# A change to a kernel

A Trainium2 kernel in raw Bass. Each change is traced through the code before it is run; then its result is given, and at the end why.

## The inputs

From the reference program:

~~~python
D_MODEL = 1024
BATCH = 1
SEQ = 1024
DEPTH = 1
DEC_BATCH = 8
DEC_SEQ = 4
PAST_LEN = 8192
PAGE_SIZE = 128
D_A = D_MODEL // 2
H_A = 4
DK = D_A // H_A
DV = D_A // H_A
D_B = D_MODEL - D_A
POOL_WINDOWS = (2, 4, 8, 16)
POOL_GROUP = D_B // len(POOL_WINDOWS)
POOL_HIST = max(POOL_WINDOWS) - 1
D_MIX = D_A + D_B
D_IN = 4 * D_A + D_B
CHUNK = 64
N_EXPERTS = 32
TOP_K = 4
D_FF = 1024
SWIGLU_LIMIT = 7.0
SWIGLU_ALPHA = 1.702
EPS = 1e-6
kernel_name = "hymba_hgrn2_pool_moe_adaln_step"
_drawn_inputs = setup_inputs
def setup_inputs(seed: int = 0) -> dict:
    key = jax.random.key(seed)
    ks = jax.random.split(key, 24)
    f32 = jnp.float32
    nrm = lambda k, shp, s: jax.random.normal(k, shp, f32) * s
    return {
        "x_prompt": nrm(ks[0], (BATCH, SEQ, D_MODEL), 1.0),
        "x_sample": nrm(ks[1], (DEC_BATCH, DEC_SEQ, D_MODEL), 1.0),
        "state_hgrn": nrm(ks[2], (DEPTH, DEC_BATCH, H_A, DK, DV), 0.5),
        "state_pool": nrm(ks[3], (DEPTH, DEC_BATCH, POOL_HIST, D_B), 1.0),
        "c_prompt": nrm(ks[4], (BATCH, D_MODEL), 1.0),
        "c_sample": nrm(ks[5], (DEC_BATCH, D_MODEL), 1.0),
        "w_ada": nrm(ks[6], (DEPTH, D_MODEL, 6 * D_MODEL), 0.5 * D_MODEL ** -0.5),
        "b_ada": nrm(ks[7], (DEPTH, 6 * D_MODEL), 0.02),
        "norm1": 1.0 + nrm(ks[8], (DEPTH, D_MODEL), 0.02),
        "norm2": 1.0 + nrm(ks[9], (DEPTH, D_MODEL), 0.02),
        "w_in": nrm(ks[10], (DEPTH, D_MODEL, D_IN), D_MODEL ** -0.5),
        "lower_bounds": nrm(ks[11], (DEPTH + 1, D_A), 0.5),
        "hgrn_norm": 1.0 + nrm(ks[12], (DEPTH, H_A, DV), 0.02),
        "w_pool": nrm(ks[13], (DEPTH, len(POOL_WINDOWS), POOL_GROUP, POOL_GROUP), POOL_GROUP ** -0.5),
        "pool_scale": 1.0 + nrm(ks[14], (DEPTH, D_B), 0.1),
        "w_out": nrm(ks[15], (DEPTH, D_MIX, D_MODEL), D_MIX ** -0.5),
        "w_router": nrm(ks[16], (DEPTH, D_MODEL, N_EXPERTS), D_MODEL ** -0.5),
        "b_router": nrm(ks[17], (DEPTH, N_EXPERTS), 0.01),
        "w_gu": nrm(ks[18], (DEPTH, N_EXPERTS, D_MODEL, 2 * D_FF), D_MODEL ** -0.5),
        "b_gu": nrm(ks[19], (DEPTH, N_EXPERTS, 2 * D_FF), 0.02),
        "w_down": nrm(ks[20], (DEPTH, N_EXPERTS, D_FF, D_MODEL), D_FF ** -0.5),
        "b_down": nrm(ks[21], (DEPTH, N_EXPERTS, D_MODEL), 0.02),
        "final_norm": 1.0 + nrm(ks[22], (D_MODEL,), 0.02),
    }
def setup_inputs(seed=0):
    import zlib
    import numpy as np
    out = dict(_drawn_inputs(seed))
    spreads = {}
    factors = {'norm1': 3.156,
     'norm2': 3.0,
     'hgrn_norm': 5.531,
     'b_router': 20.056,
     'b_gu': 8.0,
     'b_down': 42.403,
     'final_norm': 7.897}
    for name, (base, spread) in spreads.items():
        noise = np.random.default_rng([zlib.crc32(name.encode()), seed]).standard_normal(out[name].shape)
        drawn = base * np.exp(spread * noise) if base else spread * noise
        out[name] = __import__('jax').numpy.asarray(drawn.astype(out[name].dtype))
    for name, factor in factors.items():
        out[name] = (out[name] * factor).astype(out[name].dtype)
    return out
~~~

## The kernel

This version passes the check below. Parts that the changes do not touch are left out, as marked.

~~~python
from contextlib import ExitStack
import concourse.bass as bass
from concourse import mybir
F32 = mybir.dt.float32
F32R = mybir.dt.float32r
I32 = mybir.dt.int32
U32 = mybir.dt.uint32
ALU = mybir.AluOpType
ACT = mybir.ActivationFunctionType
AX = mybir.AxisListType.X
P = 128
D = 1024
KT = D // P
# ... lines 14 to 18 left out
NTOK = 1024
NB, TS = 8, 4
NS = NB * TS
TILES = NTOK // P
NT = NTOK + NS
NC = 1 + NB
MODS = 6
SH1, SC1, G1, SH2, SC2, G2 = range(MODS)
E = 32
TOPK = 4
FF = 1024
FT = FF // P
# ... lines 31 to 42 stand in the diff
    def __init__(self, nc, phase):
        super().__init__()
        self.nc, self.phase = nc, phase
    def __missing__(self, name):
        self[name] = self.nc.alloc_semaphore(f"{self.phase}_{name}")
        return self[name]
    def clear(self):
        self.nc.clear_and_free_semaphores(list(self.values()))
        self.nc.all_engine_barrier()
def first_tile(t):
    return isinstance(t, int) and t == 0
def modulation(nc, a, scratch):
    NP = MODS * D // 512
    BUF = 3
    s = Signals(nc, "ada")
    with ExitStack() as ctx:
        def sb(name, shape, dt=F32):
            return ctx.enter_context(nc.sbuf_tensor(name, shape, dt))
        wada = [sb(f"wada{j}", [P, KT, 512]) for j in range(BUF)]
# ... lines 62 to 64 left out
        sig = sb("sig", [NC, D])
        ident = sb("identa", [P, P])
        cT = sb("cT", [P, KT * NC])
        blank = sb("blank", [P, SLOTS // P, 2], I32)
        pt = ctx.enter_context(nc.psum_tensor("pt", [P, 512], F32))
# ... lines 70 to 73 left out
        def _(sp):
            sp.dma_start(c9[0:1, :], a["c_prompt"]).then_inc(s["c_in"], 16)
            sp.dma_start(c9[1:NC, :], a["c_sample"]).then_inc(s["c_in"], 16)
            with sp.Fori(0, NP // BUF) as i:
                for j in range(BUF):
# ... lines 79 to 82 left out
                    sp.dma_start(bada[j][:, :], a["b_ada"][0:1, cols].broadcast_to([NC, 512])).then_inc(s[f"b_in{j}"], 16)
        @block.gpsimd
        def _(pool):
            pool.memset(ident[:, :], 0.0).then_inc(s["ident0"], 1)
            pool.wait_ge(s["ident0"], 1)
            pool.affine_select(out=ident[:, :], in_=ident[:, :], compare_op=ALU.not_equal, fill=1.0,
                               base=0, pattern=[[-1, P]], channel_multiplier=1).then_inc(s["ident"], 1)
            pool.memset(blank[:, :, 0], 0)
            pool.iota(blank[:, :, 1], [[1, SLOTS // P]], base=NT * TOPK, channel_multiplier=SLOTS // P).then_inc(s["blank"], 1)
            pool.wait_ge(s["blank"], 1)
            pool.dma_start(scratch["slots"].rearrange("(p n) c -> p n c", p=P), blank[:, :, :]).then_inc(s["list_out"], 16)
# ... lines 94 to 139 left out
def mixing(nc, a, scratch, out, keep):
    s = Signals(nc, "mix")
    with ExitStack() as ctx:
        def sb(name, shape, dt=F32):
            return ctx.enter_context(nc.sbuf_tensor(name, shape, dt))
        probs, pdense = keep["probs"], keep["pdense"]
        ident = keep["ident"]
# ... lines 147 to 200 left out
        im = {n: sb("im_" + n, [P, E]) for n in ("m", "t", "cum", "le", "lem", "hot")}
        ic = sb("ic", [P, 16])
        tab_f = sb("tab_f", [ITEMS + 1, 3], I32)
# ... lines 204 to 208 left out
        pA, pB, pQ, pF, pV, pI, pG, pW = (ctx.enter_context(nc.psum_tensor(n, [P, 512], F32))
# ... lines 210 to 249 left out
                sp.sem_inc(s["met"], 1)
# ... lines 251 to 286 left out
        def pe_tile(pe, t, T, G, blocks, sample):
# ... lines 288 to 294 left out
            for half, bank in enumerate((pA, pB)):
                pe.wait_ge(s["h1"], 2 * t + half + 1)
                for c in range(4):
                    kt = half * 4 + c
# ... lines 299 to 366 left out
            else:
# ... lines 368 to 378 left out
                for j in range(NB):
                    bank = (pG, pF)[j % 2]
# ... lines 381 to 401 left out
            for half, bank in enumerate((pA, pB)):
                pe.wait_ge(s["h2"], 2 * t + half + 1)
                for c in range(4):
                    kt = half * 4 + c
# ... lines 406 to 531 left out
            dve.sem_inc(s["met"], 1)
# ... lines 533 to 570 left out
        def dve_tile(dve, t, T, G, blocks, sample):
# ... lines 572 to 608 left out
                dve.sem_inc(s["met"], 1)
# ... lines 610 to 644 left out
            if sample:
                for j in range(NB):
                    dve.wait_ge(s["S_s_mm"], j + 1)
                    bank = (pG, pF)[j % 2]
                    for m in range(H):
                        c = m * NS + j * TS + TS - 1
                        dve.scalar_tensor_tensor(out=S0[:, j, m, :], in0=S0[:, j, m, :], scalar=eb[:, c:c + 1],
                                                 in1=bank[:, m * P:(m + 1) * P], op0=ALU.mult, op1=ALU.add).then_inc(s["S_s"], 1)
            for j, bank in enumerate((pW, pQ)):
                dve.wait_ge(s["out_mm"], 2 * t + j + 1)
                cut = slice(j * 512, (j + 1) * 512)
                dve.tensor_tensor(h[0:T, cut], bank[0:T, :], gate1[0:T, cut], ALU.mult).then_inc(s["gated"], 1)
# ... lines 657 to 661 left out
            for half in range(2):
                cut = slice(half * 512, (half + 1) * 512)
                dve.scalar_tensor_tensor(out=h[0:T, cut], in0=x[0:T, cut], scalar=rs[0:T, 1:2], in1=mul2[0:T, cut], op0=ALU.mult, op1=ALU.mult).then_inc(s["h20"], 1)
                dve.wait_ge(s["h20"], 2 * t + half + 1)
                dve.tensor_tensor(h[0:T, cut], h[0:T, cut], add2[0:T, cut], ALU.add).then_inc(s["h2"], 1)
# ... lines 667 to 669 left out
        def _(dve):
            dve.sem_inc(s["h2_out"], 16)
            dve.sem_inc(s["slotc_free"], 1)
            dve.wait_ge(s["cnt"], 1)
# ... lines 674 to 680 left out
            dve.tensor_tensor(lbd[:, :], cols[:, 0:H], cols[:, H:2 * H], ALU.subtract).then_inc(s["lbd"], 1)
            dve.wait_ge(s["lb"], 1)
            dve.tensor_scalar(oml[:, :], lb[:, :], -1.0, 1.0, ALU.mult, ALU.add)
            dve.wait_ge(s["rows_in"], 16 * 9)
            dve.scalar_tensor_tensor(out=mul1[:, :], in0=mul1[:, :], scalar=1.0, in1=x[:, :], op0=ALU.add, op1=ALU.mult)
            dve.scalar_tensor_tensor(out=mul2[:, :], in0=mul2[:, :], scalar=1.0, in1=h[:, :], op0=ALU.add, op1=ALU.mult).then_inc(s["x_free"], 1)
# ... lines 687 to 689 left out
            with dve.Fori(1, TILES) as t:
                dve_tile(dve, t, P, P, BLOCKS, False)
            dve.wait_ge(s["rows_s"], 16 * (2 + 5 * NB))
            dve.scalar_tensor_tensor(out=mul1[0:NS, :], in0=mul1[0:NS, :], scalar=1.0, in1=x[0:NS, :], op0=ALU.add, op1=ALU.mult)
            dve.scalar_tensor_tensor(out=mul2[0:NS, :], in0=mul2[0:NS, :], scalar=1.0, in1=h[0:NS, :], op0=ALU.add, op1=ALU.mult).then_inc(s["rows_s_set"], 1)
            dve.wait_ge(s["rows_s_set"], 1)
            dve.memset(A[0:NS, 0:H * NS], 0.0)
            dve_tile(dve, TILES, NS, TS, BLOCKS_S, True)
            dve_route(dve, TILES, NS)
            M = ITEMS + 1
            dve.wait_ge(s["rank_used"], TILES + 1)
            cnt = pos
            dve.wait_ge(s["slotc"], TILES + 1)
            dve.tensor_tensor(cnt[:, :], slot0[:, :], region0[:, :], ALU.subtract).then_inc(s["im0"], 1)
# ... lines 704 to 711 stand in the diff
                step += 1
                dve.wait_ge(s["im0"], step)
            dve.tensor_tensor_scan(im["cum"][:, :], ones[:, 0:E], im["m"][:, :], 0.0, ALU.mult, ALU.add).then_inc(s["im1"], 1)
            dve.wait_ge(s["im1"], 1)
            dve.tensor_scalar(im["le"][0:M, :], im["cum"][0:M, :], iota_p[0:M, 0:1], None, ALU.is_le).then_inc(s["im1"], 1)
            dve.wait_ge(s["im1"], 2)
            dve.tensor_reduce(ic[0:M, 0:1], im["le"][0:M, :], AX, ALU.add)
            dve.tensor_tensor(im["lem"][0:M, :], im["le"][0:M, :], im["m"][0:M, :], ALU.mult).then_inc(s["im1"], 1)
            dve.wait_ge(s["im1"], 3)
            dve.tensor_reduce(ic[0:M, 1:2], im["lem"][0:M, :], AX, ALU.add)
            dve.tensor_scalar(im["hot"][0:M, :], iota_e[0:M, :], ic[0:M, 0:1], None, ALU.is_equal).then_inc(s["im1"], 1)
            dve.wait_ge(s["im1"], 4)
            dve.tensor_tensor(ic[0:M, 2:3], iota_p[0:M, 0:1], ic[0:M, 1:2], ALU.subtract)
            dve.tensor_tensor(im["hot"][0:M, :], im["hot"][0:M, :], cnt[0:M, :], ALU.mult).then_inc(s["im1"], 1)
            dve.wait_ge(s["im1"], 5)
            dve.tensor_reduce(ic[0:M, 3:4], im["hot"][0:M, :], AX, ALU.add)
            dve.tensor_scalar(ic[0:M, 4:5], ic[0:M, 2:3], float(ITEM), None, ALU.mult).then_inc(s["im1"], 1)
            dve.wait_ge(s["im1"], 6)
# ... lines 730 to 750 stand in the diff
            pool.sem_inc(s["met"], 1)
            for c in range(TOPK):
                pool.indirect_dma_start(scratch["slots"][:, :], bass.IndirectOffsetOnAxis(ap=slotc[0:T, c:c + 1], axis=0),
                                        entry[0:T, c, :], None).then_inc(s["listed"], 16)
        def pool_listed(pool, t):
            pool.wait_ge(s["listed"], 64 * t + 64)
            pool.sem_inc(s["slotc_free"], 1)
        def pool_tile(pool, t, T, G, blocks, sample):
            done = t + 1
            n = H * T
            if not first_tile(t):
                pool_route(pool, t - 1, P)
            pool.wait_ge(s["f"], done)
            pool.sem_inc(s["met"], 1)
            pool.tensor_scalar(k[:, 0:n], f[:, 0:n], -1.0, 1.0, ALU.mult, ALU.add).then_inc(s["k"], 1)
# ... lines 766 to 781 left out
            src = vxs if sample else vx[:, :, :].unsqueeze(2)
# ... lines 783 to 786 left out
            for g, w in enumerate(WINDOWS):
                sh = w // 2
                nw = width - sh
                dst = bufs[g % 2][:, 0:(H - g) * nb * nw].rearrange("p (h b t) -> p h b t", b=nb, t=nw)
# ... lines 791 to 793 left out
                pool.tensor_tensor(dst, c[:, :, :, sh:width], c[:, :, :, 0:nw], ALU.add).then_inc(s["win"], 1)
# ... lines 795 to 797 left out
                pool.tensor_tensor(d_out, dst[:, 0, :, nw - tt:nw], ic_v, ALU.mult).then_inc(s["mean"], 1)
                cur, width = dst, nw
            pool.wait_ge(s["mean"], 4 * t + 4)
            pool.tensor_tensor(pw1[:, 0:n].rearrange("p (h b t) -> p h b t", h=H, b=nb), wd[:, 0:n].rearrange("p (h b t) -> p h b t", h=H, b=nb),
                               src[:, :, :, HIST:HIST + tt], ALU.subtract).then_inc(s["pool_d"], 1)
            if not sample:
                pool.wait_ge(s["pool_d"], done)
                pool.sem_inc(s["met"], 1)
# ... lines 806 to 827 left out
        def _(pool):
# ... lines 829 to 873 left out
            pool.tensor_scalar(slot0[:, :], iota_e[:, :], float(REGION), 0.0, ALU.mult, ALU.add)
            pool.tensor_scalar(region0[:, :], iota_e[:, :], float(REGION), 0.0, ALU.mult, ALU.add)
            for g, w in enumerate(WINDOWS):
                last = pool.tensor_scalar(icnt[:, g, :], wd[:, 0:P], float(w), 1.0, ALU.min, ALU.mult)
            last.then_inc(s["cnt"], 1)
            pool.wait_ge(s["icnt_r"], 1)
            pool.engine_nop().then_inc(s["consts"], 1)
            pool.sem_inc(s["carried"], 1)
            def prompt_tile(t):
                pool_tile(pool, t, P, P, BLOCKS, False)
                pool.tensor_copy(vx[:, :, 0:HIST], vx[:, :, P:P + HIST]).then_inc(s["carried"], 1)
            prompt_tile(0)
            with pool.Fori(1, TILES) as t:
                prompt_tile(t)
            pool_tile(pool, TILES, NS, TS, BLOCKS_S, True)
            pool_route(pool, TILES, NS)
            pool.wait_ge(s["listed"], 64 * (TILES + 1))
# ... lines 891 to 1234 stand in the diff
        def sb(name, shape, dt=F32):
            return ctx.enter_context(nc.sbuf_tensor(name, shape, dt))
        def two(name, shape, dt=F32):
            return [sb(f"{name}{j}", shape, dt) for j in range(2)]
        s = Signals(nc, "cmb")
        probs, pdense, ident = keep["probs"], keep["pdense"], keep["ident"]
        gate2, gate2_s, fnorm = sb("gate2", [P, D]), sb("gate2_s", [NS, D]), sb("fnorm", [P, D])
        bdown = sb("bdown", [E, D])
        eps = sb("epsc", [P, 1])
        pr, pd, pT = two("pr", [P, TOPK]), two("pd", [P, E]), two("pT", [E, P])
        yk = two("yk", [P, TOPK, D])
        x1, acc, res, sq = two("x1c", [P, D]), two("acc", [P, D]), two("res", [P, D]), sb("sq", [P, D])
# ... lines 1247 to 1251 left out
        def all_tiles(eng, body, T_last=NS):
            with eng.Fori(0, PAIRS) as i:
                for u in range(2):
                    body(i, u, P, i * 2 + u, False)
# ... lines 1256 to 1273 left out
        def _(sp):
            sp.dma_start(gate2[:, :], scratch["mod"][0:1, G2 * D:].broadcast_to([P, D])).then_inc(s["rows"], 16)
            for j in range(NB):
                sp.dma_start(gate2_s[j * TS:(j + 1) * TS, :], scratch["mod"][1 + j:2 + j, G2 * D:].broadcast_to([TS, D])).then_inc(s["rows"], 16)
            sp.dma_start(fnorm[:, :], a["final_norm"].unsqueeze(0).broadcast_to([P, D])).then_inc(s["rows"], 16)
            sp.dma_start(bdown[:, :], a["b_down"][0]).then_inc(s["rows"], 16)
            def tile(i, u, T, t, sample):
                sp.wait_ge(s[f"sum{u}"], i + 1)
                rows = scratch["y"].rearrange("(t c) d -> t (c d)", c=TOPK)
                sp.dma_start(yk[u][0:T, :, :].rearrange("p c d -> p (c d)"), rows[NTOK:NT, :] if sample else rows[bass.ds(t * P, P), :]).then_inc(s[f"yk{u}"], 16)
                src = scratch["x1"][NTOK:NT, :] if sample else scratch["x1"][bass.ds(t * P, P), :]
                sp.dma_start(x1[u][0:T, :], src).then_inc(s[f"x1{u}"], 16)
# ... lines 1286 to 1311 left out
        def _(act):
# ... lines 1313 to 1317 left out
            def norm(i, u, T, t, sample):
# ... lines 1319 to 1324 left out
                dst = out["y_s"].rearrange("b t d -> (b t) d") if sample else out["y_p"][0, bass.ds(t * P, P), :]
# ... lines 1326 to 1356 left out
def build(nc, a, out):
    def dram(name, shape, dt=F32):
        return nc.dram_tensor(name, shape, dt, kind="Internal").ap()
    scratch = {
# ... lines 1361 to 1367 left out
    with ExitStack() as ctx:
        keep = {
            "probs": ctx.enter_context(nc.sbuf_tensor("probs", [P, TILES + 1, TOPK], F32)),
            "pdense": ctx.enter_context(nc.sbuf_tensor("pdense", [P, TILES + 1, E], F32)),
            "ident": ctx.enter_context(nc.sbuf_tensor("ident", [P, P], F32)),
# ... lines 1373 to 1394 left out
~~~

## The check

Each version is built for the chip and then run in the instruction-level simulator with its race detector on. The run must end, and the outputs must be finite and agree with the reference within bounds. A version can fail by a data race, a semaphore race, a deadlock, NaN or inf, wrong values, a read of memory that it has not written, or a refusal by the build. The simulator fills memory that was never written with NaN and refuses most reads of bytes that still belong to an earlier tile.

## Change 1, to the kernel above

~~~diff
--- before.py
+++ after.py
@@ -31,12 +31,12 @@
 LIMIT = 7.0
 ALPHA = 1.702
 EPS = 1e-6
-ITEM = 256
+ITEM = P
+TAIL = 0
 REGION = -(-NT // ITEM) * ITEM
 SLOTS = E * REGION
 ITEMS = E + NT * TOPK // ITEM
-SIZES = (128, 136, 144, 152, 160, 168, 176, 192, 208, 224, 256)
-IDLE = len(SIZES)
+IDLE = 1
 BLOCKS = (1, 2, 4, 8, 16, 32, 64)
 BLOCKS_S = (1, 2)
 class Signals(dict):
@@ -704,8 +704,8 @@
             dve.wait_ge(s["im0"], 1)
             dve.tensor_scalar(im["m"][:, :], cnt[:, :], 0.0, None, ALU.is_gt).then_inc(s["im0"], 1)
             step = 2
-            for c in range(1, REGION // ITEM):
-                dve.tensor_scalar(im["t"][:, :], cnt[:, :], float(c * ITEM), None, ALU.is_gt).then_inc(s["im0"], 1)
+            for c in range(1, -(-(NT - TAIL) // ITEM)):
+                dve.tensor_scalar(im["t"][:, :], cnt[:, :], float(c * ITEM + TAIL), None, ALU.is_gt).then_inc(s["im0"], 1)
                 step += 1
                 dve.wait_ge(s["im0"], step)
                 dve.tensor_tensor(im["m"][:, :], im["m"][:, :], im["t"][:, :], ALU.add).then_inc(s["im0"], 1)
@@ -730,21 +730,11 @@
             dve.tensor_tensor(ic[0:M, 5:6], ic[0:M, 3:4], ic[0:M, 4:5], ALU.subtract).then_inc(s["im1"], 1)
             dve.wait_ge(s["im1"], 7)
             dve.scalar_tensor_tensor(out=ic[0:M, 6:7], in0=ic[0:M, 0:1], scalar=float(REGION), in1=ic[0:M, 4:5], op0=ALU.mult, op1=ALU.add)
-            dve.tensor_scalar(ic[0:M, 7:8], ic[0:M, 0:1], float(E), float(IDLE), ALU.is_equal, ALU.mult)
-            dve.tensor_scalar(ic[0:M, 8:9], ic[0:M, 5:6], float(SIZES[0]), None, ALU.is_gt).then_inc(s["im1"], 1)
-            step = 8
-            for size in SIZES[1:-1]:
-                dve.wait_ge(s["im1"], step)
-                dve.tensor_tensor(ic[0:M, 7:8], ic[0:M, 7:8], ic[0:M, 8:9], ALU.add).then_inc(s["im1"], 1)
-                dve.wait_ge(s["im1"], step + 1)
-                dve.tensor_scalar(ic[0:M, 8:9], ic[0:M, 5:6], float(size), None, ALU.is_gt).then_inc(s["im1"], 1)
-                step += 2
-            dve.wait_ge(s["im1"], step)
-            dve.tensor_tensor(ic[0:M, 7:8], ic[0:M, 7:8], ic[0:M, 8:9], ALU.add).then_inc(s["im1"], 1)
-            dve.wait_ge(s["im1"], step + 1)
+            dve.tensor_scalar(ic[0:M, 7:8], ic[0:M, 0:1], float(E), float(IDLE), ALU.is_equal, ALU.mult).then_inc(s["im1"], 1)
+            dve.wait_ge(s["im1"], 8)
             dve.tensor_copy(tab_f[:, 0:1], ic[0:M, 7:8])
             dve.tensor_scalar(tab_f[:, 1:2], ic[0:M, 0:1], float(E - 1), None, ALU.min)
-            dve.tensor_scalar(tab_f[:, 2:3], ic[0:M, 6:7], float(SLOTS - ITEM), None, ALU.min).then_inc(s["items"], 1)
+            dve.tensor_scalar(tab_f[:, 2:3], ic[0:M, 6:7], float(SLOTS - ITEM - TAIL), None, ALU.min).then_inc(s["items"], 1)
         def pool_route(pool, t, T):
             done = t + 1
             pool.wait_ge(s["slotc"], done)
@@ -891,344 +881,281 @@
     s.clear()
 def experts(nc, a, scratch):
     s = Signals(nc, "moe")
-    UNITS, GU = FT + 4, FT
-    PIECES, RAW = UNITS // 2, 3
-    SPLIT, AHEAD, BANKS = 4, 3, 3
+    GRAINS, RING = 2 * KT, 8
+    ORDER = [(kt, b) for kt in range(4) for b in range(2)] + [(kt, b) for b in range(2) for kt in range(4, KT)]
+    FREED = [ORDER.index((kt, 1)) + 1 for kt in range(KT)]
+    DN = KT // 2
     with ExitStack() as ctx:
         def sb(name, shape, dt=F32):
             return ctx.enter_context(nc.sbuf_tensor(name, shape, dt))
         def ps(name):
             return ctx.enter_context(nc.psum_tensor(name, [P, 512], F32))
-        raw = [sb(f"raw{j}", [P, 2, KT, 256]) for j in range(RAW)]
-        hi = [sb(f"hi{j}", [P, 2, KT, P], F32R) for j in range(SPLIT)]
-        lo = [sb(f"lo{j}", [P, 2, KT, P], F32R) for j in range(SPLIT)]
+        raw = [sb(f"raw{c}", [P, 2, 1024]) for c in range(KT + DN)]
+        hi = [sb(f"hi{j}", [P, 2, 512], F32R) for j in range(RING)]
+        lo = [sb(f"lo{j}", [P, 2, 512], F32R) for j in range(RING)]
         table = sb("table", [1, (ITEMS + 1) * 3], I32)
         identm = sb("identm", [P, P])
-        idx = sb("idx", [P, 2, 2], I32)
+        bgu = sb("bgu", [2 * E, 2 * FF], F32R)
+        eye = sb("eye", [2 * E, E])
+        sel = sb("sel", [2 * E, P], F32R)
+        idx = sb("idx", [P, 2], I32)
         dest = sb("dest", [P, 2], I32)
-        xg = [sb(f"xg{m}", [P, D]) for m in range(2)]
-        xs = sb("xs", [P, KT, 2, ITEM], F32R)
-        brow = sb("brow", [2 * FT, P])
-        bcol = sb("bcol", [P, 2 * FT])
-        low = [[sb(f"low{j}{u}", [P, ITEM]) for u in range(2)] for j in range(2)]
-        gate, sig, up, glu, act1 = ([sb(f"{n}{j}", [P, ITEM]) for j in range(2)] for n in ("gatem", "sigm", "upm", "glum", "actm"))
-        acts = sb("acts", [P, FT, 2, ITEM], F32R)
-        yT = sb("yT", [P, KT, ITEM])
-        y = [sb(f"y{m}", [P, D]) for m in range(2)]
+        xg = sb("xg", [P, D])
+        xs = sb("xs", [P, KT, 2, P], F32R)
+        gate, sig, up = (sb(n, [P, 512]) for n in ("gatem", "sigm", "upm"))
+        act1 = sb("actm", [P, FF])
+        aT = sb("aT", [P, FT, P])
+        y = sb("y", [P, D])
+        pg = [[ps(f"pg{u}{b}") for b in range(2)] for u in range(2)]
+        py = [ps("py0"), ps("py1")]
         pt = [ps("pt0"), ps("pt1")]
-        pz = [[ps(f"pz{j}{u}").rearrange("p (h n) -> p h n", h=2) for u in range(2)] for j in range(BANKS)]
         block = ctx.enter_context(nc.Block())
-        gu_view = a["w_gu"][0].rearrange("e (k p) (u n) -> e u p k n", p=P, u=2)
-        dn_view = a["w_down"][0].rearrange("e (k p) (q n) -> e q p k n", p=P, n=256)
-        bgu_view = a["b_gu"][0].rearrange("e (j p) -> e j p", p=P)
+        gu_view = a["w_gu"][0].rearrange("e (k p) n -> e k p n", p=P)
+        dn_view = a["w_down"][0].rearrange("e (k p) n -> e p k n", p=P)
         def field(eng, i, c, top):
             return eng.value_load(table[0:1, bass.ds(i * 3 + c, 1)], min_val=0, max_val=top)
-        def per_class(eng, body):
+        def each_item(eng, body):
             with eng.Fori(0, ITEMS) as i:
                 cls = field(eng, i, 0, IDLE)
-                def choose(low, high):
-                    if high - low == 1:
-                        body(i, SIZES[low])
-                        return
-                    mid = (low + high) // 2
-                    with eng.If(cls < mid):
-                        choose(low, mid)
-                    with eng.Else():
-                        choose(mid, high)
                 with eng.If(cls < IDLE):
-                    choose(0, len(SIZES))
-        def raw_unit(k):
-            piece = raw[k // 2 % RAW]
-            if k < GU:
-                return piece[:, :, :, k % 2 * P:(k % 2 + 1) * P]
-            return piece[:, k % 2, :, :].rearrange("p k (u n) -> p u k n", u=2)
+                    body(i)
+        def grain(q):
+            kt, b = ORDER[q % GRAINS]
+            return raw[kt][:, :, b * 512:(b + 1) * 512]
         @block.sync
         def _(sp):
             sp.dma_start(table[:, :], scratch["table"].rearrange("i c -> (i c)").unsqueeze(0)).then_inc(s["table"], 16)
+            for half in range(2):
+                sp.dma_start(raw[KT + DN - 1][half * E:(half + 1) * E, :, :].rearrange("e u n -> e (u n)"), a["b_gu"][0]).then_inc(s["b_in"], 16)
             sp.wait_ge(s["table"], 16)
-            def load(e, q):
-                for u in range(2):
-                    src = (gu_view[bass.ds(e, 1), u, :, :, q * 256:(q + 1) * 256] if q < GU // 2
-                           else dn_view[bass.ds(e, 1), 2 * q - GU + u])
-                    sp.dma_start(raw[q % RAW][:, u, :, :], src.rearrange("o p k n -> (o p) k n")).then_inc(s[f"raw{q % RAW}"], 16)
-            def load_bias(e):
-                sp.dma_start(brow[:, :], bgu_view[bass.ds(e, 1)].rearrange("o j p -> (o j) p")).then_inc(s["brow"], 16)
-            def load_slots(item):
-                first = field(sp, item, 2, SLOTS - ITEM)
-                for m in range(2):
-                    sp.dma_start(idx[:, m, :], scratch["slots"][bass.ds(first + m * P, P), :]).then_inc(s["idx"], 16)
-            load_slots(0)
+            def load(e, c):
+                if c < KT:
+                    dst, src = raw[c][:, :, :].rearrange("p u n -> p (u n)"), gu_view[bass.ds(e, 1), c].rearrange("o p n -> (o p) n")
+                else:
+                    dst, src = raw[c][:, :, :], dn_view[bass.ds(e, 1), :, 2 * (c - KT):2 * (c - KT) + 2, :].rearrange("o p k n -> (o p) k n")
+                sp.dma_start(dst, src).then_inc(s[f"raw{c}"], 16)
             e0 = field(sp, 0, 1, E - 1)
-            load_bias(e0)
-            for q in range(RAW):
-                if q == 1:
-                    sp.wait_ge(s["xg"], 32)
-                load(e0, q)
-            with sp.Fori(0, ITEMS) as i:
-                cls = field(sp, i, 0, IDLE)
-                with sp.If(cls < IDLE):
-                    e = field(sp, i, 1, E - 1)
-                    e_next = field(sp, i + 1, 1, E - 1)
-                    for q in range(RAW, PIECES + RAW):
-                        sp.wait_ge(s["lo"], i * UNITS + 2 * (q - RAW) + 2)
-                        load(e if q < PIECES else e_next, q % PIECES)
-                        if q == RAW + 1:
-                            sp.wait_ge(s["dest"], i + 1)
-                            load_slots(i + 1)
-                        if q == RAW:
-                            sp.wait_ge(s["bcol_ps"], i + 1)
-                            load_bias(e_next)
-                    with sp.If(field(sp, i + 1, 0, IDLE) == IDLE):
-                        for j in range(RAW):
-                            sp.wait_ge(s[f"raw{j}"], i * 64 + 96)
-                        sp.sem_inc(s["met"], 1)
+            for c in range(KT + DN):
+                if c == KT + DN - 1:
+                    sp.wait_ge(s["bgu"], 1)
+                load(e0, c)
+            def reload(i, e_next, c):
+                if c < KT:
+                    sp.wait_ge(s["gu_done"], i * GRAINS + FREED[c])
+                elif c < KT + DN - 1:
+                    sp.wait_ge(s["dn_done"], i * (DN - 1) + c - KT + 1)
+                else:
+                    sp.wait_ge(s["y_mm1"], i + 1)
+                load(e_next, c)
+            def item(i):
+                e_next = field(sp, i + 1, 1, E - 1)
+                for c in range(RING // 2):
+                    reload(i, e_next, c)
+                with sp.If(field(sp, i + 1, 0, IDLE) < IDLE):
+                    for c in range(RING // 2, KT + DN):
+                        reload(i, e_next, c)
+            each_item(sp, item)
         @block.gpsimd
         def _(pool):
             pool.memset(identm[:, :], 0.0).then_inc(s["ident0"], 1)
             pool.wait_ge(s["ident0"], 1)
             pool.affine_select(out=identm[:, :], in_=identm[:, :], compare_op=ALU.not_equal, fill=1.0,
                                base=0, pattern=[[-1, P]], channel_multiplier=1).then_inc(s["ident"], 1)
-            def gather(item, m):
-                pool.wait_ge(s["idx"], item * 32 + 32)
+            pool.wait_ge(s["table"], 16)
+            def load_slots(item):
+                first = field(pool, item, 2, SLOTS - ITEM)
+                pool.dma_start(idx[:, :], scratch["slots"][bass.ds(first, P), :]).then_inc(s["idx"], 16)
+            def gather(item):
+                pool.wait_ge(s["idx"], item * 16 + 16)
                 pool.sem_inc(s["met"], 1)
-                pool.indirect_dma_start(xg[m][:, :], None, scratch["h2"][:, :],
-                                        bass.IndirectOffsetOnAxis(ap=idx[:, m, 0:1], axis=0)).then_inc(s["xg"], 16)
-            def item(i, n):
-                for j in range(GU + 1):
-                    if j < GU:
-                        c = j % 2
-                        pool.wait_ge(s["read"], i * UNITS + j + 1 + BANKS)
-                        pool.sem_inc(s["met"], 1)
-                        pool.tensor_scalar(up[c][:, 0:n], up[c][:, 0:n], -LIMIT, LIMIT, ALU.max, ALU.min).then_inc(s["clip"], 1)
-                        pool.wait_ge(s["sig"], i * GU + j + 1)
-                        pool.tensor_tensor(glu[c][:, 0:n], gate[c][:, 0:n], sig[c][:, 0:n], ALU.mult).then_inc(s["glu"], 1)
-                    if j:
-                        c = j - 1
-                        pool.wait_ge(s["ahi"], i * GU + c + 1)
-                        pool.tensor_tensor(acts[:, c, 1, 0:n], act1[c % 2][:, 0:n], acts[:, c, 0, 0:n].bitcast(F32), ALU.subtract).then_inc(s["alo"], 1)
-                    if j == 1:
-                        pool.wait_ge(s["y_out"], i * 32 + 32)
-                        pool.sem_inc(s["y_free"], 1)
-                        pool.wait_ge(s["x_ps"], i * 4 + 4)
-                        pool.sem_inc(s["met"], 1)
-                        pool.tensor_copy(dest[:, :], idx[:, :, 1]).then_inc(s["dest"], 1)
-                    if j in (3, 4):
-                        gather(i + 1, j - 3)
+                pool.indirect_dma_start(xg[:, :], None, scratch["h2"][:, :],
+                                        bass.IndirectOffsetOnAxis(ap=idx[:, 0:1], axis=0)).then_inc(s["xg"], 16)
+            load_slots(0)
+            gather(0)
+            pool.dma_start(dest[:, :], scratch["slots"][0:P, :]).then_inc(s["y_out"], 16)
+            def item(i):
+                pool.wait_ge(s["y_out"], i * 16 + 16)
+                pool.wait_ge(s["xg"], i * 16 + 16)
+                pool.sem_inc(s["met"], 1)
+                pool.tensor_copy(dest[:, :], idx[:, :]).then_inc(s["dest"], 1)
                 pool.wait_ge(s["dest"], i + 1)
-                pool.wait_ge(s["y0"], 2 * i + 3)
-                pool.wait_ge(s["y1"], 2 * i + 3)
+                load_slots(i + 1)
+                pool.wait_ge(s["x_ps"], i * 2 + 2)
+                gather(i + 1)
+                pool.wait_ge(s["y0"], i + 2)
+                pool.wait_ge(s["y1"], i + 2)
                 pool.sem_inc(s["met"], 1)
-                for m, rows in enumerate((min(P, n), n - P)):
-                    if rows > 0:
-                        pool.indirect_dma_start(scratch["y"][:, :], bass.IndirectOffsetOnAxis(ap=dest[0:rows, m:m + 1], axis=0),
-                                                y[m][0:rows, :], None, bounds_check=NT * TOPK - 1, oob_is_err=False)\
-                            .then_inc(s["y_out"], 32 if n <= P else 16)
+                pool.indirect_dma_start(scratch["y"][:, :], bass.IndirectOffsetOnAxis(ap=dest[:, 1:2], axis=0),
+                                        y[:, :], None, bounds_check=NT * TOPK - 1, oob_is_err=False).then_inc(s["y_out"], 16)
                 with pool.If(field(pool, i + 1, 0, IDLE) == IDLE):
-                    pool.wait_ge(s["y_out"], i * 32 + 64)
+                    pool.wait_ge(s["y_out"], i * 16 + 32)
+                    pool.wait_ge(s["xg"], i * 16 + 32)
                     pool.sem_inc(s["met"], 1)
-            pool.wait_ge(s["table"], 16)
-            for m in range(2):
-                gather(0, m)
-            pool.dma_start(dest[:, :], scratch["slots"][0:P, :]).then_inc(s["y_out"], 32)
-            pool.sem_inc(s["alo"], 2)
-            per_class(pool, item)
+            each_item(pool, item)
         @block.tensor
         def _(pe):
-            def transpose_rows(item, g):
-                m, half = g // 2, g % 2
-                if g == 0:
-                    pe.wait_ge(s["xg"], item * 32 + 32)
-                    if not first_tile(item):
-                        pe.wait_ge(s["y0"], 2 * item - 1)
-                        pe.wait_ge(s["y1"], 2 * item - 1)
-                elif g > 1:
-                    pe.wait_ge(s["xlo"], item * 4 + g - 1)
+            def transpose_rows(item, half):
+                if half == 0:
+                    pe.wait_ge(s["xg"], item * 16 + 16)
+                else:
+                    pe.wait_ge(s["xlo"], item * 2 + 1)
                 for c in range(4):
-                    last = pe.transpose(pt[half][:, c * P:(c + 1) * P], xg[m][:, (half * 4 + c) * P:(half * 4 + c + 1) * P], identm[:, :])
+                    last = pe.transpose(pt[1][:, c * P:(c + 1) * P], xg[:, (half * 4 + c) * P:(half * 4 + c + 1) * P], identm[:, :])
                 last.then_inc(s["x_ps"], 1)
-            def transpose_bias(item):
-                pe.wait_ge(s["brow"], item * 16 + 16)
-                pe.wait_ge(s["xlo"], item * 4 + 3)
-                pe.sem_inc(s["met"], 1)
-                pe.transpose(pt[0][:, 0:2 * FT], brow[:, :], identm[0:2 * FT, 0:2 * FT]).then_inc(s["bcol_ps"], 1)
-            def product(k, u, kt, moving, n):
-                bank, wh, wl = pz[k % BANKS][u], hi[k % SPLIT][:, u, kt, :], lo[k % SPLIT][:, u, kt, :]
-                both = lambda: pe.matmul(bank[:, :, 0:n], wh, moving[:, kt, :, 0:n], start=(kt == 0), stop=(kt == KT - 1))
-                if kt == 0:
-                    both()
-                last = pe.matmul(bank[:, 0, 0:n], wl, moving[:, kt, 0, 0:n], start=False, stop=False)
-                return both() if kt else last
-            def transpose_y(i, n, half):
-                pe.wait_ge(s["read"], i * UNITS + GU + 2 * half + 2 + BANKS)
-                pe.wait_ge(s["y0"], 2 * i + 2) if half else pe.wait_ge(s["bcol"], i + 2)
-                pe.wait_ge(s["y1"], 2 * i + 2) if half else pe.wait_ge(s["xlo"], i * 4 + 8)
-                for m, rows in enumerate((min(P, n), n - P)):
-                    if rows > 0:
-                        for c in range(4):
-                            bank, at = (pt[m], c * P) if n > P else (pt[c // 2], c % 2 * P)
-                            last = pe.transpose(bank[0:rows, at:at + P], yT[:, half * 4 + c, m * P:m * P + rows], identm[:, :])
-                last.then_inc(s["y_ps"], 1)
-            def item(i, n):
-                for k in range(UNITS):
-                    if k == 0:
-                        pe.wait_ge(s["xlo"], i * 4 + 4)
-                    if k == GU:
-                        transpose_rows(i + 1, 0)
+            def transpose_act(i, b):
+                pe.wait_ge(s["act"], i * 2 + b + 1)
+                for c in range(4):
+                    last = pe.transpose(pt[0][:, c * P:(c + 1) * P], act1[:, (b * 4 + c) * P:(b * 4 + c + 1) * P], identm[:, :])
+                last.then_inc(s["aT_ps"], 1)
+            def down(i, kt, n):
+                return pe.matmul(py[n][:, :], aT[:, kt, :], raw[KT + kt // 2][:, kt % 2, n * 512:(n + 1) * 512],
+                                 start=(kt == 0), stop=(kt == KT - 1))
+            def item(i):
+                for q, (kt, b) in enumerate(ORDER):
+                    if kt == 0:
+                        if b == 0:
+                            pe.wait_ge(s["sel"], i + 1)
+                            pe.wait_ge(s["xlo"], i * 2 + 2)
+                        pe.wait_ge(s["up"], i * 2 + 1 + b)
+                        for u in range(2):
+                            pe.matmul(pg[u][b][:, :], sel[:, :], bgu[:, u * FF + b * 512:u * FF + (b + 1) * 512], start=True, stop=False)
+                    pe.wait_ge(s["lo"], i * GRAINS + q + 1)
+                    wh, wl = hi[q % RING], lo[q % RING]
+                    for u in range(2):
+                        pe.matmul(pg[u][b][:, :], xs[:, kt, 0, :], wh[:, u, :], start=False, stop=False)
+                        pe.matmul(pg[u][b][:, :], xs[:, kt, 0, :], wl[:, u, :], start=False, stop=False)
+                    for u in range(2):
+                        last = pe.matmul(pg[u][b][:, :], xs[:, kt, 1, :], wh[:, u, :], start=False, stop=(kt == KT - 1))
+                    last.then_inc(s["gu_done"], 1)
+                transpose_act(i, 0)
+                transpose_rows(i + 1, 0)
+                pe.wait_ge(s["aT"], i * 2 + 1)
+                pe.wait_ge(s["y0"], i + 1)
+                pe.wait_ge(s["y1"], i + 1)
+                for kt in range(KT - 2):
+                    if kt % 2 == 0:
+                        pe.wait_ge(s[f"raw{KT + kt // 2}"], i * 16 + 16)
+                    if kt == 2:
+                        transpose_act(i, 1)
+                    if kt == 3:
                         transpose_rows(i + 1, 1)
-                        pe.wait_ge(s["alo"], i * GU + GU)
-                    pe.wait_ge(s["lo"], i * UNITS + k + 1)
-                    pe.wait_ge(s["read"], i * UNITS + k + 1)
-                    moving = xs if k < GU else acts
-                    if k == GU:
-                        steps = [(u, kt) for u in range(2) for kt in range(KT - 2)] + [(u, kt) for kt in (KT - 2, KT - 1) for u in range(2)]
-                    else:
-                        steps = [(u, kt) for u in range(2) for kt in range(KT)]
-                    for at, (u, kt) in enumerate(steps):
-                        if k == GU and u == 0 and kt >= KT - 2:
-                            pe.wait_ge(s["alo"], i * GU + kt + 3)
-                        last = product(k, u, kt, moving, n)
-                    last.then_inc(s["unit_mm"], 1)
-                    if k == GU:
-                        transpose_rows(i + 1, 2)
-                        transpose_rows(i + 1, 3)
-                    if k == GU + 1:
-                        transpose_bias(i + 1)
-                    if k == GU + 2:
-                        transpose_y(i, n, 0)
-                transpose_y(i, n, 1)
+                    if kt == 4:
+                        pe.wait_ge(s["aT"], i * 2 + 2)
+                    for n in range(2):
+                        last = down(i, kt, n)
+                    if kt % 2:
+                        last.then_inc(s["dn_done"], 1)
+                pe.wait_ge(s[f"raw{KT + DN - 1}"], i * 16 + 16)
+                for n in range(2):
+                    for kt in (KT - 2, KT - 1):
+                        last = down(i, kt, n)
+                    last.then_inc(s[f"y_mm{n}"], 1)
             pe.wait_ge(s["ident"], 1)
             pe.wait_ge(s["table"], 16)
-            pe.sem_inc(s["unit_mm"], 1)
-            for g in range(4):
-                transpose_rows(0, g)
-            transpose_bias(0)
-            per_class(pe, item)
+            for half in range(2):
+                transpose_rows(0, half)
+            pe.wait_ge(s["bgu"], 1)
+            each_item(pe, item)
         @block.scalar
         def _(act):
-            def split_hi(i, k):
-                kk = k % UNITS
-                q = kk // 2
-                act.wait_ge(s[f"raw{q % RAW}"], (i + k // UNITS) * 64 + q // RAW * 32 + 32)
-                if k >= AHEAD:
-                    act.wait_ge(s["unit_mm"], i * UNITS + k - AHEAD + 1)
-                act.activation(hi[kk % SPLIT][:, :, :, :], raw_unit(kk), ACT.Copy).then_inc(s["hi"], 1)
-            def rows_hi(item, g):
-                m, half = g // 2, g % 2
-                act.wait_ge(s["x_ps"], item * 4 + g + 1)
-                act.activation(xs[:, half * 4:half * 4 + 4, 0, m * P:(m + 1) * P], pt[half][:, :].rearrange("p (k t) -> p k t", k=4), ACT.Copy).then_inc(s["xhi"], 1)
-            def act_hi(i, n, j):
-                act.wait_ge(s["act"], i * GU + j + 1)
-                act.activation(acts[:, j, 0, 0:n], act1[j % 2][:, 0:n], ACT.Copy).then_inc(s["ahi"], 1)
-            def y_out(i, n, half):
-                act.wait_ge(s["y_ps"], 2 * i + half + 1)
-                if half == 0:
-                    act.wait_ge(s["y_free"], i + 1)
-                w = 512 if n > P else 256
-                act.activation(y[0][0:min(P, n), half * 512:half * 512 + w], pt[0][0:min(P, n), 0:w], ACT.Copy).then_inc(s["y0"], 1)
-            def item(i, n):
-                for k in range(UNITS):
-                    c = k % 2
-                    if k == GU:
-                        act_hi(i, n, GU - 1)
-                        rows_hi(i + 1, 0)
-                        rows_hi(i + 1, 1)
-                    if k == GU + 1:
-                        rows_hi(i + 1, 2)
-                        rows_hi(i + 1, 3)
-                    if k == UNITS - 1:
-                        y_out(i, n, 0)
-                    act.wait_ge(s["unit_mm"], i * UNITS + k + 2)
-                    act.wait_ge(s["read"], i * UNITS + k - 1 + BANKS)
-                    for u in range(2):
-                        part, to = pz[k % BANKS][u][:, 1, 0:n], low[c][u][:, 0:n]
-                        if k < GU:
-                            act.activation(to, part, ACT.Identity, bias=bcol[:, u * FT + k:u * FT + k + 1]).then_inc(s[f"low{u}"], 1)
-                        else:
-                            act.activation(to, part, ACT.Copy).then_inc(s[f"low{u}"], 1)
-                    if k != GU - 1:
-                        split_hi(i, k + AHEAD)
-                    if k < GU:
-                        act.wait_ge(s["gate"], i * GU + k + 1)
-                        act.activation(sig[c][:, 0:n], gate[c][:, 0:n], ACT.Sigmoid, scale=ALPHA).then_inc(s["sig"], 1)
-                    if 1 <= k < GU:
-                        act_hi(i, n, k - 1)
-                    if k == GU - 1:
-                        split_hi(i, k + AHEAD)
-                y_out(i, n, 1)
+            def split_hi(i, q):
+                kt, b = ORDER[q % GRAINS]
+                act.wait_ge(s[f"raw{kt}"], (i + q // GRAINS) * 16 + 16)
+                if q >= RING:
+                    act.wait_ge(s["gu_done"], i * GRAINS + q - RING + 1)
+                act.activation(hi[q % RING][:, :, :], grain(q), ACT.Copy).then_inc(s["hi"], 1)
+            def rows_hi(item, half):
+                act.wait_ge(s["x_ps"], item * 2 + half + 1)
+                act.activation(xs[:, half * 4:half * 4 + 4, 0, :], pt[1][:, :].rearrange("p (k t) -> p k t", k=4), ACT.Copy).then_inc(s["xhi"], 1)
+            def squash(i, b):
+                act.wait_ge(s["gate"], i * 2 + b + 1)
+                act.activation(sig[:, :], gate[:, :], ACT.Sigmoid, scale=ALPHA).then_inc(s["sig"], 1)
+            def act_cols(i, b):
+                act.wait_ge(s["aT_ps"], i * 2 + b + 1)
+                act.activation(aT[:, b * 4:b * 4 + 4, :], pt[0][:, :].rearrange("p (k t) -> p k t", k=4), ACT.Copy).then_inc(s["aT"], 1)
+            def item(i):
+                for q in range(RING, GRAINS):
+                    split_hi(i, q)
+                squash(i, 0)
+                for q in range(3):
+                    split_hi(i, GRAINS + q)
+                act_cols(i, 0)
+                squash(i, 1)
+                rows_hi(i + 1, 0)
+                split_hi(i, GRAINS + 3)
+                act_cols(i, 1)
+                rows_hi(i + 1, 1)
+                for q in range(4, RING):
+                    split_hi(i, GRAINS + q)
+                act.wait_ge(s["y_mm0"], i + 1)
+                act.wait_ge(s["y_out"], i * 16 + 16)
+                act.activation(y[:, 0:512], py[0][:, :], ACT.Copy).then_inc(s["y0"], 1)
             act.sem_inc(s["y0"], 1)
+            act.wait_ge(s["b_in"], 32)
+            act.activation(bgu[:, :], raw[KT + DN - 1][0:2 * E, :, :].rearrange("e u n -> e (u n)"), ACT.Copy).then_inc(s["bgu_hi"], 1)
             act.wait_ge(s["table"], 16)
-            for g in range(4):
-                rows_hi(0, g)
-            for k in range(AHEAD):
-                split_hi(0, k)
-            act.wait_ge(s["bcol"], 1)
-            per_class(act, item)
+            for half in range(2):
+                rows_hi(0, half)
+            for q in range(RING):
+                split_hi(0, q)
+            each_item(act, item)
         @block.vector
         def _(dve):
-            def split_lo(i, k):
-                kk = k % UNITS
-                dve.wait_ge(s["hi"], i * UNITS + k + 1)
-                dve.tensor_tensor(lo[kk % SPLIT][:, :, :, :], raw_unit(kk), hi[kk % SPLIT][:, :, :, :].bitcast(F32), ALU.subtract).then_inc(s["lo"], 1)
-            def rows_lo(item, g):
-                m, half = g // 2, g % 2
-                dve.wait_ge(s["xhi"], item * 4 + g + 1)
-                def part(h):
-                    return xs[:, half * 4:half * 4 + 4, h, m * P:(m + 1) * P]
-                dve.tensor_tensor(part(1), pt[half][:, :].rearrange("p (k t) -> p k t", k=4), part(0).bitcast(F32), ALU.subtract).then_inc(s["xlo"], 1)
-            def bias_cols(item):
-                dve.wait_ge(s["bcol_ps"], item + 1)
-                dve.tensor_copy(bcol[:, :], pt[0][:, 0:2 * FT]).then_inc(s["bcol"], 1)
-                dve.wait_ge(s["bcol"], item + 1)
-            def finish(i, n, j):
-                dve.wait_ge(s["clip"], i * GU + j + 1)
-                dve.wait_ge(s["glu"], i * GU + j + 1)
-                dve.wait_ge(s["alo"], i * GU + j + 1)
-                dve.scalar_tensor_tensor(out=act1[j % 2][:, 0:n], in0=up[j % 2][:, 0:n], scalar=1.0, in1=glu[j % 2][:, 0:n],
+            def split_lo(i, q):
+                dve.wait_ge(s["hi"], i * GRAINS + q + 1)
+                dve.tensor_tensor(lo[q % RING][:, :, :], grain(q), hi[q % RING][:, :, :].bitcast(F32), ALU.subtract).then_inc(s["lo"], 1)
+            def rows_lo(item, half):
+                dve.wait_ge(s["xhi"], item * 2 + half + 1)
+                dve.tensor_tensor(xs[:, half * 4:half * 4 + 4, 1, :], pt[1][:, :].rearrange("p (k t) -> p k t", k=4),
+                                  xs[:, half * 4:half * 4 + 4, 0, :].bitcast(F32), ALU.subtract).then_inc(s["xlo"], 1)
+            def swiglu(i, b):
+                dve.wait_ge(s["gu_done"], i * GRAINS + (GRAINS - 4 if b == 0 else GRAINS))
+                if b:
+                    dve.wait_ge(s["act"], i * 2 + 1)
+                dve.tensor_scalar(gate[:, :], pg[0][b][:, :], LIMIT, None, ALU.min).then_inc(s["gate"], 1)
+                dve.tensor_scalar(up[:, :], pg[1][b][:, :], -LIMIT, LIMIT, ALU.max, ALU.min).then_inc(s["up"], 1)
+                dve.wait_ge(s["sig"], i * 2 + b + 1)
+                dve.tensor_tensor(gate[:, :], gate[:, :], sig[:, :], ALU.mult).then_inc(s["glu"], 1)
+                dve.wait_ge(s["glu"], i * 2 + b + 1)
+                dve.wait_ge(s["up"], i * 2 + b + 3)
+                dve.scalar_tensor_tensor(out=act1[:, b * 512:(b + 1) * 512], in0=up[:, :], scalar=1.0, in1=gate[:, :],
                                          op0=ALU.add, op1=ALU.mult).then_inc(s["act"], 1)
-            def y_out(i, n, half):
-                dve.wait_ge(s["y_ps"], 2 * i + half + 1)
-                if half == 0:
-                    dve.wait_ge(s["y_free"], i + 1)
-                if n > P:
-                    dve.tensor_copy(y[1][0:n - P, half * 512:(half + 1) * 512], pt[1][0:n - P, :]).then_inc(s["y1"], 1)
-                else:
-                    dve.tensor_copy(y[0][0:n, half * 512 + 256:(half + 1) * 512], pt[1][0:n, 0:256]).then_inc(s["y1"], 1)
-            def item(i, n):
-                for k in range(UNITS):
-                    if k == GU:
-                        finish(i, n, GU - 1)
-                        rows_lo(i + 1, 0)
-                        rows_lo(i + 1, 1)
-                    if k == GU + 1:
-                        rows_lo(i + 1, 2)
-                        rows_lo(i + 1, 3)
-                    if k == GU + 2:
-                        bias_cols(i + 1)
-                    if k == UNITS - 1:
-                        y_out(i, n, 0)
-                    c, gu = k % 2, k < GU
-                    bank0, bank1 = pz[k % BANKS]
-                    to0, to1 = (gate[c], up[c]) if gu else (yT[:, 2 * (k - GU), :], yT[:, 2 * (k - GU) + 1, :])
-                    dve.wait_ge(s["low0"], i * UNITS + k + 1)
-                    dve.tensor_tensor(to0[:, 0:n], bank0[:, 0, 0:n], low[c][0][:, 0:n], ALU.add).then_inc(s["add0"], 1)
-                    dve.wait_ge(s["low1"], i * UNITS + k + 1)
-                    dve.tensor_tensor(to1[:, 0:n], bank1[:, 0, 0:n], low[c][1][:, 0:n], ALU.add).then_inc(s["read"], 1)
-                    if gu:
-                        dve.wait_ge(s["add0"], i * UNITS + k + 1)
-                        dve.tensor_scalar(gate[c][:, 0:n], gate[c][:, 0:n], LIMIT, None, ALU.min).then_inc(s["gate"], 1)
-                    if 1 <= k < GU:
-                        finish(i, n, k - 1)
-                    split_lo(i, k + AHEAD - 1)
-                y_out(i, n, 1)
-            dve.sem_inc(s["read"], BANKS)
+            def select(item):
+                e = field(dve, item, 1, E - 1)
+                dve.tensor_copy(sel[:, :].unsqueeze(1), eye[:, bass.ds(e, 1)].unsqueeze(2).broadcast_to([2 * E, 1, P])).then_inc(s["sel"], 1)
+            def item(i):
+                for q in range(RING, GRAINS):
+                    split_lo(i, q)
+                swiglu(i, 0)
+                for q in range(2):
+                    split_lo(i, GRAINS + q)
+                swiglu(i, 1)
+                rows_lo(i + 1, 0)
+                split_lo(i, GRAINS + 2)
+                split_lo(i, GRAINS + 3)
+                rows_lo(i + 1, 1)
+                for q in range(4, RING):
+                    split_lo(i, GRAINS + q)
+                select(i + 1)
+                dve.wait_ge(s["y_mm1"], i + 1)
+                dve.wait_ge(s["y_out"], i * 16 + 16)
+                dve.tensor_copy(y[:, 512:1024], py[1][:, :]).then_inc(s["y1"], 1)
             dve.sem_inc(s["y1"], 1)
+            dve.sem_inc(s["up"], 2)
+            dve.wait_ge(s["ident"], 1)
+            for half in range(2):
+                dve.tensor_copy(eye[half * E:(half + 1) * E, :], identm[half * E:(half + 1) * E, half * E:(half + 1) * E])
+            dve.engine_nop().then_inc(s["eye"], 1)
+            dve.wait_ge(s["eye"], 1)
+            dve.wait_ge(s["bgu_hi"], 1)
+            dve.tensor_tensor(bgu[E:2 * E, :], raw[KT + DN - 1][E:2 * E, :, :].rearrange("e u n -> e (u n)"), bgu[E:2 * E, :].bitcast(F32), ALU.subtract).then_inc(s["bgu"], 1)
             dve.wait_ge(s["table"], 16)
-            for g in range(4):
-                rows_lo(0, g)
-            for k in range(AHEAD - 1):
-                split_lo(0, k)
-            bias_cols(0)
-            per_class(dve, item)
+            select(0)
+            for half in range(2):
+                rows_lo(0, half)
+            for q in range(RING):
+                split_lo(0, q)
+            each_item(dve, item)
     s.clear()
 def combination(nc, a, scratch, out, keep):
     with ExitStack() as ctx:
~~~

### Trace

1. Hunks in order.
 - Constants: `ITEM` 256→128, `TAIL = 0`, `SIZES` gone, `IDLE = 1`; `REGION`, `SLOTS`, `ITEMS` follow.
 - Item counting: loop bound and threshold for `im["t"]`, semaphore `im0`.
 - Table: the class ladder on `ic` column 8 is removed, `im1` waits shortened, the clamp on `tab_f` column 2 altered.
 - `experts`: rewritten. Buffers `raw` x12, rings `hi`/`lo` x8, `bgu`, `eye`, `sel`, `idx`, `dest`, `xg`, `xs`, `gate`, `sig`, `up`, `act1`, `aT`, `y`; PSUM `pg` x4, `py` x2, `pt` x2; all five engine programs.

2. Constants. NT = 1056, so REGION = 9*128 = 1152, SLOTS = 36864, ITEMS = 32 + 4224//128 = 65. The sum of ceil(count/128) is at most 65, so row 65 is always idle and the table has 66 rows, which fit `0:M` on 128 partitions. `blank` becomes [128, 288, 2] and `(p n)` divides exactly. Its destinations begin at 4224, just above the bound 4223.

3. Counting. `range(1, 9)` gives thresholds 128..1024; a count of 1056 gives m = 9, as needed. The stepping on `im0` is untouched. In the table, `im1` is 7 before the class instruction, which now increments to 8, and `wait_ge(s["im1"], 8)` matches. Column 6 is written just before on VectorE, whose queue is strict FIFO, so the later completion covers it. Column 8 has no remaining printed reader. Class is 1 exactly when column 0 is 32, otherwise 0.

4. Space. `raw` 98304, rings 65536, `table` 792, `identm` 512, `bgu` 8192, `eye` 128, `sel` 512, `idx`+`dest` 16, `xg` 4096, `xs` 8192, gate/sig/up 6144, `act1`, `aT`, `y` 12288: 204712 bytes. Printed `keep` adds 1808, giving 206520. The Trainium skill's SBUF page gives about 208 KiB usable, 212992; about 6.3 KiB remains. Any `keep` entries in the omitted lines are not seen. PSUM: 4+2+2 = 8 banks exactly, each [P,512] fp32.

5. Bias setup. Both copies of `b_gu` land in raw[11] partitions 0:64 (`b_in` 32). ScalarE rounds all into `bgu`, then VectorE overwrites rows 32:64 with raw minus rounded. `eye` rows 32:64 come from `identm[32:64, 32:64]`, again an identity. So `sel.T @ bgu` adds high and low of expert e. Does raw[11] get overwritten early? `sp.wait_ge(s["bgu"], 1)` stands before `load(e0, 11)`. VectorE's two SBUF inputs both start at partition 32. `eye` is read by `select(0)` after the `eye` wait, whose `engine_nop` travels the FIFO engine queue.

6. Layout. raw[c] flattened is [gate 1024 | up 1024]; `grain` takes `[:, :, b*512:...]`, so `wh[:, 0]` is gate and `wh[:, 1]` up, matching `bgu` columns `u*FF + b*512`. Down: raw[8+kt//2][:, kt%2] holds rows kt*128 onward, and `aT[:, kt]` is the transpose of act1 columns kt*128 onward. All operands of the gate/up products are F32R; the down product is F32 on both sides.

7. Rings. ORDER indices: (0..3, b) at 0..7, (4..7, 0) at 8..11, (4..7, 1) at 12..15; FREED = 2,4,6,8,13,14,15,16. Grain q=8 overwrites hi[0] after `gu_done` ≥ 16i+1, which implies PE finished grain 0, after `lo`, so VectorE's reads ended too. Grain 16 waits 16i+9, the release of grain 8. `lo` is protected through `hi`. `hi` counts: 8 in the prelude, then 16 per item, so grain q of item i is 16i+q+1. Reloading raw[4] waits 16i+13, after its last use at index 12. raw[8..10] wait `dn_done` 3i+1..3i+3; raw[11] waits `y_mm1`.

8. PSUM `pg`. `up` starts at 2. Item 0 needs 1 and 2; item 1 needs 3 and 4, reached after VectorE read the banks for b=0 and b=1. The gate read precedes the up read in the FIFO. Each bank has one `start=True`, the bias product, and groups open together are in different banks, so the `first_mm` clearing of a bank harms no other group.

9. `pt`. `transpose_rows(i+1, 0)` writes pt[1] after PE passed `xlo` ≥ 2i+2; half 1 waits `xlo` 2i+3. ScalarE and VectorE reads are separated by `xhi`. pt[0]: `transpose_act(i, 1)` follows the `aT` 2i+1 wait, and the next item's follows `aT` 2i+2. Are `xs` bytes rewritten while item i uses them? `x_ps` comes from a PE instruction after all 16 grains, and matmuls complete in program order.

10. SwiGLU. b=0 waits 16i+12, the exact end of the b=0 grains; b=1 waits 16i+16 and `act` 2i+1. `sig` separates ScalarE's read of `gate` from the in-place product. The `up` wait is 2i+b+3, equal to the initial 2 plus 2i+b+1. Across items, `act1`, `gate` and `up` are protected since 16i+12 follows PE's wait for `act` 2i.

11. Deadlock, middle item. ScalarE: grains 8..15, squash 0, grains 16..18, act_cols 0, squash 1, rows_hi 0, grain 19, act_cols 1, rows_hi 1, grains 20..23. VectorE: grains 8..15, swiglu 0, 16..17, swiglu 1, rows_lo 0, 18..19, rows_lo 1, 20..23. swiglu 1 needs squash 1, which needs act_cols 0, which needs swiglu 0 and all grains on PE. PE's second act transpose (kt=2) needs swiglu 1; rows half 1 (kt=3) needs rows_lo 0, which precedes VectorE's wait for grain 18. Grain 19 on ScalarE needs `gu_done` 16i+12 and raw[1], reloaded at 16i+4. No circle.

12. GpSimd. `dest` is copied after y_out ≥ 16i+16; `load_slots(i+1)` follows the finished gather (`xg`) and copy (`dest`). `gather(i+1)` waits x_ps 2i+2, the last read of `xg`. The scatter waits y0 and y1 ≥ i+2. ScalarE and VectorE wait y_out 16i+16 before refilling `y`. PE waits y0/y1 ≥ i+1 before `py`: initial 1 plus i items.

13. Last item. When the next is idle, SP still loads raw[0..3], which ScalarE's unconditional grains 16..23 consume; raw[4..11] are not loaded and not read. The idle row's slot start is clamped to 36736 and its expert to 31, so the prefetch gather uses written slots. GpSimd waits for `y_out` and `xg`; ScalarE waits cover the four raw loads. Nothing is left in flight at `s.clear()`.

14. Numerics and padding. Unused rows gather token 0 and scatter to indices above 4223, skipped by `bounds_check`. Only the lo×lo term is dropped, and the down product is full fp32, so accuracy should hold.

15. Weighing. No printed line yields a fault. The riskiest new access is the reuse of raw[11], first for `b_gu` and then for down weights, closed by `sp.wait_ge(s["bgu"], 1)`; the cross-item reuse of `pg` is closed by `pe.wait_ge(s["up"], i * 2 + 1 + b)`. Residual doubt is the unseen `keep` space. The forecast is a pass.

Verdict before the run: it passes the check (chance of passing: 85 in 100).

### Result

The version passed the check. It also gave the right result on a Trainium2 chip.

## Why change 1 passed

A near version deadlocked:

~~~text
DeadlockException: Deadlock detected!
simulate(): machine quiescent with 6 timeline(s) still parked — deadlock:
  The program has branches, so an instruction said to be still to come may never run.
  Core 0: ACT is stuck at I-3157 (RegisterAlu, just before kernel.py:1062): moe_raw0 (Sem102) is 784 and must be >= 800. Everything found on this core that adds to it has run; SP I-2572 (DMACopy, kernel.py:936) is the last in program order.
[cut]
~~~

From that version to this one:

~~~diff
--- before.py
+++ after.py
@@ -940,16 +940,20 @@
                     sp.wait_ge(s["bgu"], 1)
                 load(e0, c)
-            with sp.Fori(0, ITEMS) as i:
-                cls = field(sp, i + 1, 0, IDLE)
-                with sp.If(cls < IDLE):
-                    e_next = field(sp, i + 1, 1, E - 1)
-                    for c in range(KT + DN):
-                        if c < KT:
-                            sp.wait_ge(s["gu_done"], i * GRAINS + FREED[c])
-                        elif c < KT + DN - 1:
-                            sp.wait_ge(s["dn_done"], i * (DN - 1) + c - KT + 1)
-                        else:
-                            sp.wait_ge(s["y_mm1"], i + 1)
-                        load(e_next, c)
+            def reload(i, e_next, c):
+                if c < KT:
+                    sp.wait_ge(s["gu_done"], i * GRAINS + FREED[c])
+                elif c < KT + DN - 1:
+                    sp.wait_ge(s["dn_done"], i * (DN - 1) + c - KT + 1)
+                else:
+                    sp.wait_ge(s["y_mm1"], i + 1)
+                load(e_next, c)
+            def item(i):
+                e_next = field(sp, i + 1, 1, E - 1)
+                for c in range(RING // 2):
+                    reload(i, e_next, c)
+                with sp.If(field(sp, i + 1, 0, IDLE) < IDLE):
+                    for c in range(RING // 2, KT + DN):
+                        reload(i, e_next, c)
+            each_item(sp, item)
         @block.gpsimd
         def _(pool):
~~~

The easiest place to break is the last real item. ScalarE and VectorE always prepare grains 16 to 23 of the next item: `split_hi(i, GRAINS + q)` waits for `raw{kt}` at `(i + q // GRAINS) * 16 + 16`, whether or not the next row is idle. These grains map to `ORDER[0]` to `ORDER[7]`, so exactly `raw[0]` to `raw[3]`.

SP must therefore load those four pieces even when row i + 1 is idle. The line that does so is `for c in range(RING // 2): reload(i, e_next, c)`, which stands outside the inner `If`. Only pieces 4 to 11, which nothing reads after the last item, depend on `field(sp, i + 1, 0, IDLE) < IDLE`.

The near version put every load of its loop under `cls = field(sp, i + 1, 0, IDLE)`; only the first `load(e0, c)` of each piece stood outside. Its message shows `moe_raw0` at 784, which is 49 loads, while ACT needs 800, which is 50. By the code, 800 = (i + 1) * 16 + 16 gives i = 48. Row 49 was then idle, so SP skipped the fiftieth load. The rule comes from the code and the message: each wait needs an increment that really runs. The chip run of this version also gave the right result; the near version on a chip is not run.

The trace in hindsight. The forecast was right. Step 13 decided it: "SP still loads raw[0..3], which ScalarE's unconditional grains 16..23 consume". Its clamp, 36864 - 128 = 36736, recounts correctly. Step 15 named the `raw[11]` reuse as the riskiest access, though the near run shows the tail loads were the fragile place; both were closed.



Step 4 left the unseen `keep` entries open. Its printed total, 204712 + 1808 = 206520, recounts correctly, and the build settles that doubt. The accuracy expected in step 14 is settled for the tested inputs.

To carry over. When a pipelined loop prefetches for the next item and one engine makes loads conditional on that item being real, list every unconditional wait on the other engines for the last real item and check that its increment still runs.
